# A change to a kernel

A Trainium2 kernel in raw Bass. Each change is traced through the code before it is run; then its result is given, and at the end why.

## The inputs

From the reference program:

~~~python
D_MODEL = 1024
BATCH = 1
SEQ = 512
DEPTH = 1
CHUNK = 64
D_MIX = D_MODEL
HEAD_DIM = 64
D_RWKV = D_MIX // 2
D_SB = D_MIX - D_RWKV
H_RWKV = D_RWKV // HEAD_DIM
H_SB = D_SB // HEAD_DIM
DECAY_LORA = 64
ICLR_LORA = 64
GATE_LORA = 128
VRES_LORA = 32
C_RWKV = 3 * D_RWKV + DECAY_LORA + ICLR_LORA + GATE_LORA
C_IN = C_RWKV + 3 * D_SB
SB_BLOCK = 128
N_EXPERTS = 32
TOP_K = 4
D_FF_EXPERT = D_MODEL
SWIGLU_ALPHA = 1.702
SWIGLU_LIMIT = 7.0
MOE_BLOCK = 128
NORM_EPS = 1e-6
GN_EPS = 1e-5 * HEAD_DIM
L2_EPS = 1e-12
CONV_WIDTH_A = D_MODEL // 2
CONV_K = 3
N_HEADS = 8
N_KV_GROUPS = 2
HEADS_PER_GROUP = N_HEADS // N_KV_GROUPS
ATTN_WIDTH = N_HEADS * HEAD_DIM
KV_WIDTH = N_KV_GROUPS * HEAD_DIM
CMP_BLOCK = 32
CMP_STRIDE = 16
SEL_BLOCK = 64
N_SEL = 16
WINDOW = 512
Q_BLOCK = 128
N_NSA_BRANCH = 3
ROPE_THETA = 10000.0
D_FF = 2816
N_MERGE = 2
EPS = 1e-6
NEG = -1e30
FORCE = 1e9
IN_COLS = sum(SPLIT_SIZES)
_drawn_inputs = setup_inputs
def setup_inputs(seed=0):
    out = dict(first_inputs(seed))
    for name, value in second_inputs(seed + 1).items():
        if name != "x":
            out[name + "_2"] = value
    return out
def setup_inputs(seed=0):
    import zlib
    import numpy as np
    out = dict(_drawn_inputs(seed))
    spreads = {}
    factors = {'norm1_g': 4.444,
     'decay_up': 2.854,
     'iclr_a0': 3.349,
     'k_k': 15.176,
     'lnx_w': 29.619,
     'lnx_b': 28.436,
     'q_norm_g': 6.024,
     'k_norm_g': 8.0,
     'sb_out_g': 18.217,
     'router_b': 15.018,
     'exp_b1': 8.0,
     'exp_b2': 25.41,
     'norm1_g_2': 3.165,
     'q_norm_g_2': 34.812,
     'k_norm_g_2': 34.208,
     'cmp_k_pe_2': 23.743,
     'cmp_v_pe_2': 33.072,
     'norm2_g_2': 15.36,
     'ffn_conv_b_2': 22.551,
     'norm2_g': 4.672}
    for name, (base, spread) in spreads.items():
        noise = np.random.default_rng([zlib.crc32(name.encode()), seed]).standard_normal(out[name].shape)
        drawn = base * np.exp(spread * noise) if base else spread * noise
        out[name] = jnp.asarray(drawn.astype(out[name].dtype))
    for name, factor in factors.items():
        out[name] = (out[name] * factor).astype(out[name].dtype)
    return out
~~~

## The kernel

This version passes the check below. Parts that the changes do not touch are left out, as marked.

~~~python
from contextlib import ExitStack
import numpy as np
import concourse.bass as bass
from concourse import mybir
ALU = mybir.AluOpType
ACT = mybir.ActivationFunctionType
AX = mybir.AxisListType
F32 = mybir.dt.float32
I32 = mybir.dt.int32
U32 = mybir.dt.uint32
BF16 = mybir.dt.bfloat16
P = 128
T = 512
D = 1024
KD = D // P
NT = T // P
HD = 64
NH = 8
EXPERTS = 32
TOP_K = 4
# ... lines 21 to 27 left out
TURN = float(2 * np.pi)
TURN_PARTS = (6.28125, float(np.float32(0.0019350051879882812)), float(np.float32(2 * np.pi - 6.28125 - 0.0019350051879882812)))
ROUNDER = 1.5 * 2.0 ** 23
PI_LOW = 3.1415925
DECAY_K = float(np.exp(-0.5))
# ... lines 33 to 36 left out
MAX_CHUNK = 4096
SLOTS = 6
QT4 = 4
SG = 32
GROUPS = 3
CAP = GROUPS * SG
MAX_PASS = -(-T // CAP)
# ... lines 44 to 59 left out
def constants():
# ... lines 61 to 64 left out
    row, col = i[:, None], i[None, :]
    put("ident", row == col)
    put("head_ones", row // HD == col // HD)
    put("ones", 1.0)
    put("neg_tri", -1.0 * (row >= col))
    put("neg_ones", -1.0)
    put("strict", row < col)
    put("incl", row <= col)
    put("incl_too", row <= col)
    put("sb_mask", np.where(row < col, 0.0, NEG))
    r64, c64 = row % HD, i[None, :HD]
# ... lines 76 to 80 left out
    put("hsel", np.concatenate([2 * n + row // HD == i[None, :16] for n in range(HEAD_TILES)], 1))
    put("iota", col)
    put("causal", np.where(col <= row, 0.0, NEG))
    end = np.arange(32) * CMP_STRIDE + CMP_BLOCK - 1
    ok = np.stack([end[None, :] <= (row + P * q) for q in range(4)], 1)
# ... lines 86 to 89 left out
    put("token", QT4 * np.concatenate([np.concatenate([i[:, None], np.full((P, 1), t * P)], 1) for t in range(NT)], 1))
    put("quarter", row // SG)
# ... lines 92 to 149 left out
    before = [[("gu", KF - 5, 3)] * 2, [("gu", KF - 3, 3)] * 2, [("fd", 0, 7), ("fd", 0, 3)], [("fd", 1, 7), ("fd", 1, 3)]]
# ... lines 151 to 156 left out
def loop_fills():
    ends, total = [], 0
    for key in LOOP_FILLS:
        total += 4 if key[0] == "mg" else KD
        ends.append(total)
    out, done = [], 0
    for p in range(PAIRS):
        done += loop_steps(p)
        out.append([k for k, e in zip(LOOP_FILLS, ends) if done - loop_steps(p) < e <= done])
    assert done == total
    return out
def program(nc, a, out):
# ... lines 169 to 205 left out
    with ExitStack() as ctx:
        def sb(name, shape, dt=F32):
            return ctx.enter_context(nc.sbuf_tensor(name, shape, dt))
        def sem(name):
            return ctx.enter_context(nc.semaphore(name))
        ring = sb("ring", [P, SLOTS * MAX_CHUNK])
# ... lines 212 to 215 left out
        arena = sb("arena", [P, 32 * T])
# ... lines 217 to 220 left out
        small = sb("small", [P, 132])
# ... lines 222 to 228 left out
        def A(i, n=1):
            return arena[:, i * T:(i + n) * T]
        def R(i, n=1):
# ... lines 232 to 236 left out
        tables_in, x_in, up_in = (sem(n) for n in ("tables_in", "x_in", "up_in"))
        slot_in = [sem(f"slot_in{s}") for s in range(SLOTS)]
        wo_in, moe_in = sem("wo_in"), sem("moe_in")
        ada_used = sem("ada_used")
        evac = [sem(f"evac{i}") for i in range(8)]
        filled = sem("filled")
        sq_ready, ss_done, rs_ready, h_ready = (sem(n) for n in ("sq_ready", "ss_done", "rs_ready", "h_ready"))
        tables_act, tables_dve, mod_mm, z_scaled = (sem(n) for n in ("tables_act", "tables_dve", "mod_mm", "z_scaled"))
        gates_lo, kk0_ready, kk2_ready, rk_ready, mid_ready, exp_ready = (sem(n) for n in (
            "gates_lo", "kk0_ready", "kk2_ready", "rk_ready", "mid_ready", "exp_ready"))
        prep_done = sem("prep_done")
        t1_mm, t1_sb, xn_mm, x_sb, xt_mm, xt_sb = (sem(n) for n in ("t1_mm", "t1_sb", "xn_mm", "x_sb", "xt_mm", "xt_sb"))
        inv_mm, inv_sb, am_mm, am_sb, y_sb, inverse_ready = (sem(n) for n in (
            "inv_mm", "inv_sb", "am_mm", "am_sb", "y_sb", "inverse_ready"))
        w_mm, w_sb, u_mm, u_sb, y_mm, s_mm, s_sb = (sem(n) for n in (
            "w_mm", "w_sb", "u_mm", "u_sb", "y_mm", "s_mm", "s_sb"))
        var_ready, std_ready, yn_ready = sem("var_ready"), sem("std_ready"), sem("yn_ready")
        mix_ready = sem("mix_ready")
        qk2_ready, qkn_ready = sem("qk2_ready"), sem("qkn_ready")
        l_mm, ln_ready, sp_ready, r_mm, r_masked, wt_ready, o_mm, o_sb = (sem(n) for n in (
            "l_mm", "ln_ready", "sp_ready", "r_mm", "r_masked", "wt_ready", "o_mm", "o_sb"))
        on_ready = sem("on_ready")
        dve_chain, act_chain = sem("dve_chain"), sem("act_chain")
        top_ready, eg_ready, route_ready, npass_ready = (sem(n) for n in (
            "top_ready", "eg_ready", "route_ready", "npass_ready"))
        w1_in = [sem(f"w1_in{k}") for k in range(KD)]
        w2_in = [sem(f"w2_in{q}") for q in range(QT4)]
        h2_out, rows_in, y_out, idx_used, y_free = (sem(n) for n in ("h2_out", "rows_in", "y_out", "idx_used", "y_free"))
        b1_in, w1_free, w2_free = (sem(n) for n in ("b1_in", "w1_free", "w2_free"))
        oh_ready, idx_mm, idx_f, idx_sb, gx_sb, glu_ready, lin_ready, sig_ready, act_ready = (sem(n) for n in (
            "oh_ready", "idx_mm", "idx_f", "idx_sb", "gx_sb", "glu_ready", "lin_ready", "sig_ready", "act_ready"))
# ... lines 268 to 275 stand in the diff
        cw_in = sem("cw_in")
        x2_ready, sums_ready = sem("x2_ready"), sem("sums_ready")
        scaled_ready = sem("scaled_ready")
        x2_tile, sq2_ready = sem("x2_tile"), sem("sq2_ready")
        qn_sq, qn_rt, q_ready, k_ready, kc_sq, kc_rt, kc_ready = (sem(n) for n in (
            "qn_sq", "qn_rt", "q_ready", "k_ready", "kc_sq", "kc_rt", "kc_ready"))
        cs_ready, cp_exp, cp_ready, co_mm, co_sb = (sem(n) for n in ("cs_ready", "cp_exp", "cp_ready", "co_mm", "co_sb"))
        s2_mm, mx_ready, p_ready, pt_mm, pt_sb, o2_mm, yb_ready = (sem(n) for n in (
            "s2_mm", "mx_ready", "p_ready", "pt_mm", "pt_sb", "o2_mm", "yb_ready"))
        hid_mm, hid_sb, kvc_mm = (sem(n) for n in ("hid_mm", "hid_sb", "kvc_mm"))
        mg_ready, conv_ready, silu_ready, out_sent = (sem(n) for n in ("mg_ready", "conv_ready", "silu_ready", "out_sent"))
# ... lines 287 to 304 left out
        hflat = hT[:, :, :].rearrange("p k t -> p (k t)")
# ... lines 306 to 312 left out
        LOW = [packed(hflat[:, g * T:(g + 1) * T]) for g in range(NT)]
        L21 = [packed(hflat[:, (4 + g) * T:(5 + g) * T]) for g in range(NT)]
# ... lines 315 to 318 left out
        am_first = hflat[:, 0:6 * T].rearrange("p (h n) -> p h n", h=NH)
        am_second = [x.rearrange("p (h n) -> p h n", h=4) for x in (A(28, 3), A(0, 3))]
        AM = lambda k, h: am_first[:, h, :] if k % 2 == 0 else am_second[h // 4][:, h % 4, :]
        W_sb = hflat[:, 6 * T:7 * T]
        U_sb = hflat[:, 7 * T:8 * T]
# ... lines 324 to 329 left out
        mids = small[:, 0:16].rearrange("p (c k) -> p c k", c=4)
        nmids = small[:, 16:32].rearrange("p (c k) -> p c k", c=4)
        emid = small[:, 32:48].rearrange("p (c k) -> p c k", c=4)
        dec = small[:, 48:64].rearrange("p (c k) -> p c k", c=4)
        omka = small[:, 64:68]
        omu = small[:, 68:68 + NZ]
        cond = small[:, 84:92]
        sigc = small[:, 92:100]
# ... lines 338 to 344 stand in the diff
        XG = A(2, 2)[:, 0:KD * CAP].rearrange("p (k s) -> p k s", k=KD)
        wide = lambda i: A(i, 2)[:, 0:GROUPS * 256].rearrange("p (s n) -> p s n", s=GROUPS)
        G = wide(4)
        SGM = wide(6)
        LIN = wide(8)
        aT2 = A(10, 2)[:, 0:GROUPS * 256]
        aT2k = aT2.rearrange("p (s t c i) -> p s t c i", s=GROUPS, t=QT4, c=2)
        GT = G.rearrange("p s (t r c) -> p (s t) c r", t=QT4, c=2)
        Y = wide(12)
        OH = A(22)[:, 0:256].bitcast(BF16)[:, 0:NT * P].rearrange("p (t s) -> p t s", t=NT)
        OH_ID = A(22)[:, 256:320].bitcast(BF16)[:, 0:NT * 2 * GROUPS].rearrange("p (t g i) -> p t g i", t=NT, g=GROUPS)
        SLOT_GROUP = A(23)[:, 0:136].rearrange("p (t e) -> p t e", t=NT)
        SLOT_IN = A(23)[:, 136:272].rearrange("p (t e) -> p t e", t=NT)
        hid_psum = psum[:, 0:GROUPS * T].rearrange("p (s i n) -> p s i n", s=GROUPS, i=2)
        token = small[:, 4:4 + NT].bitcast(BF16).rearrange("p (t i) -> p t i", t=NT)
        picks = A(27).rearrange("p (i e) -> p i e", e=EXPERTS)
        GATE_T = A(26)[0:EXPERTS, :]
        B1_ROWS = hflat[:, 0:T]
# ... lines 363 to 369 stand in the diff
        SEL = route[:, 128:256].rearrange("p (t e) -> p t e", t=NT)
        GATE = route[:, 256:384].rearrange("p (t e) -> p t e", t=NT)
        GTMP = route[:, 384:416]
        POS = route[:, 416:416 + 4 * 34].rearrange("p (t e) -> p t e", t=NT)
        TOPV = route[:, 552:584].rearrange("p (t e) -> p t e", t=NT)
        TOPF = route[:, 584:616].rearrange("p (t e) -> p t e", t=NT)
        TOPG = route[:, 616:632].rearrange("p (t e) -> p t e", t=NT)
# ... lines 377 to 383 stand in the diff
        slot_token = small[:, 8:8 + GROUPS].bitcast(U32)
        slot_f = small[:, 0:GROUPS]
        choice_at = small[:, 48:64]
# ... lines 387 to 392 stand in the diff
        q_tok = A(0, 4).rearrange("p (t n) -> p t n", t=NT)
        kv_tok = A(4, 4).rearrange("p (t n) -> p t n", t=NT)
        kv_pe = [[A(8), A(30)], [A(9), A(31)]]
        QT = A(10, 4).rearrange("p (c t) -> p c t", c=4)
        KselT, KwinT = A(14), A(15)
        yaT = A(16, 4).rearrange("p (c t) -> p c t", c=4)
# ... lines 399 to 440 left out
        place2, total = {}, [16 * sum(v == s for v in slot_of.values()) for s in range(SLOTS)]
        last_in = {}
        before = {}
        for n, (name, reader) in enumerate(chunks2):
# ... lines 445 to 449 left out
            total[s] += 16 * (2 if name == "kc" or name[0] == "fi" else 1)
            place2[name] = (s, total[s])
        for name, reader in down_loads():
            s = (4, 1)[name[1] % 2] + name[2]
            before[name] = reader
            total[s] += 16
            place2[name] = (s, total[s])
# ... lines 457 to 459 left out
        room = [hflat.rearrange("p (k t) -> p k t", t=HALF), A(KF, 10).rearrange("p (k t) -> p k t", t=HALF)]
# ... lines 461 to 521 left out
        def _(sp):
# ... lines 523 to 531 left out
            for (kind, i), s, after in loads:
                if after is not None and kind == "ada" and s == 2 or kind == "win" and type(after) is int:
                    sp.wait_ge(ada_used, after + 1)
                elif after is not None:
# ... lines 536 to 539 left out
                dst = ring[:, s * MAX_CHUNK:s * MAX_CHUNK + KD * width].rearrange("p (k n) -> p k n", k=KD)
                sp.dma_start(dst, src).then_inc(slot_in[s], 16)
# ... lines 542 to 559 left out
            sp.sem_inc(w1_free, QT4 * KD)
            sp.sem_inc(w2_free, QT4 * KD)
            def load_w1(it, e):
                for k in range(KD):
                    sp.wait_ge(w1_free, it * (QT4 * KD) + QT4 * (k + 1))
                    sp.dma_start(w1_slot(k), w1_d[bass.ds(e, 1), k].rearrange("o p n -> p (o n)")).then_inc(w1_in[k], 16)
            def load_w2(it, e):
                for q in range(QT4):
                    sp.wait_ge(w2_free, it * (QT4 * KD) + QT4 * (2 * q + 2))
                    sp.dma_start(w2_pair(q), w2_d[bass.ds(e, 1), q].rearrange("o p n -> p (o n)")).then_inc(w2_in[q], 16)
# ... lines 570 to 574 left out
            passes = sp.value_load(n_pass[0:1, 0:1], min_val=1, max_val=MAX_PASS)
            last = sp.value_load(n_pass[0:1, 1:2], min_val=EXPERTS - 1, max_val=MAX_PASS * EXPERTS - 1)
            load_w1(1, 1)
            with sp.Fori(0, last - 1) as i:
                load_w1(i + 2, (i + 2) % EXPERTS)
                load_w2(i + 1, (i + 1) % EXPERTS)
            load_w2(last, EXPERTS - 1)
            w_in2 = a["w_in_2"][0].rearrange("(k p) n -> p k n", p=P)
            w_fi = a["w_ffn_in_2"][0].rearrange("(k p) n -> p k n", p=P)
            w_fo = a["w_ffn_out_2"][0].rearrange("(k p) n -> p k n", p=P)
# ... lines 585 to 592 stand in the diff
                got = slot_in[place2[name][0]]
                if name == "q2":
                    sp.dma_start(slot2(name, KD, 512), w_in2[:, :, Q2:Q2 + 512]).then_inc(got, 16)
                elif name == "kv2":
                    sp.dma_start(slot2(name, KD, 512), w_in2[:, :, KV2:KV2 + 512]).then_inc(got, 16)
                elif name == "kc":
                    sp.dma_start(slot2(name, KD, 280)[:, :, 0:256], w_in2[:, :, KC:KC + 256]).then_inc(got, 16)
# ... lines 600 to 603 left out
                elif name in ("wa", "wb"):
                    sp.dma_start(slot2(name, 4, D), w_a if name == "wa" else w_b).then_inc(got, 16)
# ... lines 606 to 608 left out
                elif name[0] == "w_o":
                    sp.dma_start(slot2(name, 4, D), w_o[:, 4 * name[1]:4 * name[1] + 4, :]).then_inc(got, 16)
# ... lines 611 to 626 left out
                tile_evacuated(sp, ("fd", q, 2))
                sp.dma_start(o[:, 2 * q, :], xT[:, 2 * q, :]).then_inc(out_sent, 16)
            sp.wait_ge(out_sent, 16 * KD)
        @block.gpsimd
        def _(pool):
            pool.sem_inc(idx_used, 1)
            pool.sem_inc(y_free, 1)
# ... lines 634 to 639 stand in the diff
                pool.sem_inc(pool_turn, 1)
                for g in range(GROUPS):
                    pool.indirect_dma_start(XR[:, g, :], None, h2_quarters, bass.IndirectOffsetOnAxis(ap=slot_token[:, g:g + 1], axis=0))\
# ... lines 643 to 653 stand in the diff
            y_rows = y_d.rearrange("(e s i) n -> e s i n", s=GROUPS, i=SG)
# ... lines 655 to 674 stand in the diff
                src = a[name][0].rearrange("(i d) n -> d i n", d=HD)
                for g in range(2):
                    pool.dma_start(cmp_w1[j][g * HD:(g + 1) * HD, :, :], src).then_inc(cw_in, 16)
            for j, name in enumerate(("cmp_k_w2_2", "cmp_v_w2_2")):
                pool.dma_start(cmp_w2[j * HD:(j + 1) * HD, :], a[name][0]).then_inc(cw_in, 16)
        @block.scalar
        def _(act):
# ... lines 682 to 692 left out
            def root(stage):
                if stage != 2:
                    act.wait_ge(ss_done, (1, 2, None, 3)[stage])
                act.activation(rstd, bank[SS_BANK[stage]][:, :], ACT.Sqrt, scale=1.0 / D, bias=eps(0)).then_inc(rs_ready, 1)
# ... lines 697 to 752 left out
            act.activation(small[:, 32:48], small[:, 0:16], ACT.Exp, scale=-1.0).then_inc(exp_ready, 1)
# ... lines 754 to 846 left out
            for t in range(NT):
                for i in range(2):
                    take(("ht", t, i), h2_split[:, t, 4 * i:4 * i + 4], ACT.Copy,
                         bank[plan.bank(("ht", t, i))][:, :].rearrange("p (k q r) -> p k q r", k=4, q=QT4))
# ... lines 851 to 860 left out
            passes = act.value_load(n_pass[0:1, 0:1], min_val=1, max_val=MAX_PASS)
            def load_b1(e):
                rows = a["exp_b1"][0][bass.ds(e, 1), :].rearrange("o (m q x) -> o q m x", q=QT4, x=64)
                for q in range(QT4):
                    act.dma_start(B1_ROWS[q * SG:q * SG + 1].rearrange("p (m x) -> p m x", x=64), rows[:, q]).then_inc(b1_in, 16)
# ... lines 866 to 869 left out
            with act.Fori(0, passes) as j:
                load_b1(0)
                with act.Fori(0, EXPERTS - 1) as e:
# ... lines 873 to 879 left out
                act.wait_ge(mix_mm, j * (NT + KD) + (NT + KD))
# ... lines 881 to 981 left out
            def keep(m, n, dst, reader):
# ... lines 983 to 985 left out
                take(key, dst, ACT.Copy, bank[plan.bank(key)][:, 0:HALF])
# ... lines 987 to 1009 left out
        def _(dve):
# ... lines 1011 to 1023 left out
            def row(name):
# ... lines 1025 to 1029 left out
            def conv(dst, src, w, bias, signal=None):
                if bias is None:
                    link(dve.tensor_scalar(dst, src, w[2], None, ALU.mult))
                else:
                    link(dve.tensor_scalar(dst, src, w[2], bias, ALU.mult, ALU.add))
                link(dve.scalar_tensor_tensor(out=dst[:, 1:T], in0=src[:, 0:T - 1], scalar=w[1], in1=dst[:, 1:T], op0=ALU.mult, op1=ALU.add))
                ins = dve.scalar_tensor_tensor(out=dst[:, 2:T], in0=src[:, 0:T - 2], scalar=w[0], in1=dst[:, 2:T], op0=ALU.mult, op1=ALU.add)
                if signal is None:
# ... lines 1038 to 1040 left out
            def add_product(m, n, dst, kept):
# ... lines 1042 to 1045 left out
                dve.tensor_tensor(dst, kept[0], bank[b][:, 0:HALF], ALU.add).then_inc(evac[b], 1)
# ... lines 1047 to 1093 left out
            link(dve.tensor_copy(small[:, 120:124], u_pos[:, :]))
            ang, turns = trig[:, 128:256], trig[:, 256:384]
            for t in range(NT):
                ins = dve.tensor_scalar(ang[:, t * 32:(t + 1) * 32], const("inv_freq"), small[:, 120 + t:121 + t], None, ALU.mult)
# ... lines 1098 to 1221 left out
            dve.sem_inc(qkn_ready, HEAD_TILES)
# ... lines 1223 to 1284 left out
            def take_step(step):
                if step is None:
# ... lines 1287 to 1383 left out
            for t in range(NT):
                b = plan.bank(("lg", t))
                dve.wait_ge(filled, plan.at["lg", t] + 1)
                link_evac(dve.tensor_tensor(LG[:, t, :], bank[b][:, 0:EXPERTS], row("router_b"), ALU.add), ("lg", t))
# ... lines 1388 to 1390 left out
            dve.tensor_tensor(TOPG, TOPV[:, :, 0:TOP_K], TOPV[:, :, 0:1].to_broadcast([P, NT, TOP_K]), ALU.subtract).then_inc(top_ready, 1)
# ... lines 1392 to 1394 left out
            link(dve.tensor_copy(TOPF, top_idx[:, :, :]))
            every = const("expert")[:, None, :].to_broadcast([P, NT, EXPERTS])
            for r in range(TOP_K):
                ins = dve.tensor_tensor(PICK[r], every, TOPF[:, :, r:r + 1].to_broadcast([P, NT, EXPERTS]), ALU.is_equal)
            link(ins)
            dve.tensor_tensor(SEL, PICK[0], PICK[1], ALU.add)
            link(dve.tensor_tensor(GATE, PICK[2], PICK[3], ALU.add))
            link(dve.tensor_tensor(SEL, SEL, GATE, ALU.add))
# ... lines 1403 to 1406 left out
            link(dve.tensor_tensor(TOPG, TOPG, GSUM[:, :, None].to_broadcast([P, NT, TOP_K]), ALU.mult))
            for r in range(TOP_K):
                ins = dve.tensor_tensor(PICK[r], PICK[r], TOPG[:, :, r:r + 1].to_broadcast([P, NT, EXPERTS]), ALU.mult)
            link(ins)
            dve.tensor_tensor(GATE, PICK[0], PICK[1], ALU.add)
            link(dve.tensor_tensor(PICK[2], PICK[2], PICK[3], ALU.add))
            link_to(dve.tensor_tensor(GATE, GATE, PICK[2], ALU.add), route_ready)
            for t in range(NT):
                b = plan.bank(("pos", t))
                dve.wait_ge(filled, plan.at["pos", t] + 1)
                link_evac(dve.scalar_tensor_tensor(out=POS[:, t, 0:EXPERTS], in0=bank[b][:, 0:EXPERTS], scalar=1.0, in1=SEL[:, t, :],
                                                   op0=ALU.add, op1=ALU.mult), ("pos", t))
            link(dve.tensor_scalar(POS[:, :, 0:EXPERTS], POS[:, :, 0:EXPERTS], -1.0, None, ALU.add))
            link(dve.memset(POS[:, :, EXPERTS:EXPERTS + 2], -1.0))
# ... lines 1421 to 1423 left out
            link(dve.tensor_scalar(NPF[:, 1:2], NPF[:, 0:1], CAP + 0.5, 1.0, ALU.is_gt, ALU.add))
            for n in range(2, MAX_PASS):
                link(dve.scalar_tensor_tensor(out=NPF[:, 1:2], in0=NPF[:, 0:1], scalar=n * CAP + 0.5, in1=NPF[:, 1:2],
                                              op0=ALU.is_gt, op1=ALU.add))
            link(dve.tensor_scalar(NPF[:, 2:3], NPF[:, 1:2], float(EXPERTS), -1.0, ALU.mult, ALU.add))
            dve.tensor_copy(n_pass[:, :], NPF[:, 1:3]).then_inc(npass_ready, 1)
            dve.sem_inc(lin_ready, 1)
            dve.sem_inc(ye_sb, 1)
            dve.sem_inc(aT_sb, 1)
            dve.sem_inc(gx_sb, 1)
# ... lines 1434 to 1440 stand in the diff
                dve.stream_shuffle(B1_ALL, B1_ROWS, [0] * SG).then_inc(moe_chain, 1)
            def mark_slots(j, n):
                dve.wait_ge(idx_mm, j * LOOKS + n + 1)
                for t in range(NT):
                    dve.tensor_scalar(OH[:, t, :].rearrange("p (q s) -> p q s", q=QT4), const("iota", SG)[:, None, :].to_broadcast([P, QT4, SG]), SLOT_IN[:, t, bass.ds(n, 1)], None, ALU.is_equal)
                    ins = dve.scalar_tensor_tensor(out=OH_ID[:, t, :, :], in0=const("iota", GROUPS)[:, :, None].to_broadcast([P, GROUPS, 2]),
                                                   scalar=SLOT_GROUP[:, t, bass.ds(n, 1)], op0=ALU.is_equal, op1=ALU.mult,
                                                   in1=token[:, t, None, :].to_broadcast([P, GROUPS, 2]))
                ins.then_inc(oh_ready, 1)
            def split_slots(j):
                dve.tensor_scalar(SLOT_GROUP, POS, float(SG), None, ALU.is_ge).then_inc(choice_chain, 1)
                dve.wait_ge(choice_chain, j * CHOICE_LINKS + 1)
                dve.scalar_tensor_tensor(out=SLOT_GROUP, in0=POS, scalar=2.0 * SG, in1=SLOT_GROUP, op0=ALU.is_ge, op1=ALU.add).then_inc(choice_chain, 1)
                dve.wait_ge(choice_chain, j * CHOICE_LINKS + 2)
                dve.scalar_tensor_tensor(out=SLOT_IN, in0=SLOT_GROUP, scalar=-float(SG), in1=POS, op0=ALU.mult, op1=ALU.add).then_inc(choice_chain, 1)
                dve.wait_ge(choice_chain, j * CHOICE_LINKS + 3)
            def turn_rows(j, n):
                dve.wait_ge(rows_in, (j * LOOKS + n) * (16 * GROUPS) + 16 * GROUPS)
                dve.wait_ge(w1_free, (j * EXPERTS + n) * (QT4 * KD) + QT4 * KD)
                dve.transpose(XG.rearrange("p k (g s) -> p g k s", g=GROUPS), XR.rearrange("p g (k r) -> p g k r", k=KD)).then_inc(gx_sb, 1)
            def look_up(j, n):
                i = j * LOOKS + n
                dve.wait_ge(idx_mm, i + 2)
                dve.tensor_reduce(slot_f, bank[7][:, 0:2 * GROUPS].rearrange("p (g i) -> p g i", g=GROUPS), AX.X, ALU.add).then_inc(idx_f, 1)
# ... lines 1465 to 1467 left out
            def activations(j, e):
                it = j * EXPERTS + e
                dve.wait_ge(moe_chain, it * LINKS + 1)
                dve.wait_ge(aT_sb, it + 1)
                dve.wait_ge(w1_free, it * (QT4 * KD) + 2 * QT4 * KD)
                half = lambda i: (hid_psum[:, :, i, :], B1[:, None, i, :].to_broadcast([P, GROUPS, 256]))
                dve.tensor_tensor(G, *half(0), ALU.add).then_inc(moe_chain, 1)
                dve.wait_ge(moe_chain, it * LINKS + 2)
                dve.tensor_scalar(G, G, 7.0, None, ALU.min).then_inc(glu_ready, 1)
                dve.tensor_tensor(LIN, *half(1), ALU.add).then_inc(lin_ready, 1)
                dve.wait_ge(lin_ready, it + 2)
                dve.tensor_scalar(LIN, LIN, 7.0, -7.0, ALU.min, ALU.max).then_inc(moe_chain, 1)
                dve.wait_ge(moe_chain, it * LINKS + 3)
                dve.scalar_tensor_tensor(out=LIN, in0=LIN, scalar=1.0, in1=G, op0=ALU.add, op1=ALU.mult).then_inc(moe_chain, 1)
                dve.wait_ge(moe_chain, it * LINKS + 4)
                dve.wait_ge(sig_ready, it + 1)
                dve.tensor_tensor(G, LIN, SGM, ALU.mult).then_inc(act_ready, 1)
            def turn_activations(j, e):
                it = j * EXPERTS + e
                dve.wait_ge(act_ready, it + 1)
                dve.wait_ge(w2_free, it * (QT4 * KD) + QT4 * KD)
                dve.transpose(aT2.rearrange("p (m c i) -> p m c i", c=2, i=SG), GT).then_inc(aT_sb, 1)
            def take_rows(j, e):
                it = j * EXPERTS + e
                dve.wait_ge(w2_free, it * (QT4 * KD) + 2 * QT4 * KD)
                dve.wait_ge(y_free, it + 1)
                dve.tensor_copy(Y, psum[:, 3 * T:3 * T + GROUPS * 256].rearrange("p (s n) -> p s n", s=GROUPS)).then_inc(ye_sb, 1)
            by_tile = lambda x: x.rearrange("p (t r) -> p t r", t=NT)
            with dve.Fori(0, passes) as j:
# ... lines 1497 to 1500 left out
                turn_rows(j, 0)
                bias_arrived(j, 0)
                mark_slots(j, 2)
                spread_bias()
                turn_rows(j, 1)
                activations(j, 0)
                turn_activations(j, 0)
                look_up(j, 2)
                for t in range(NT):
                    for r in range(TOP_K):
                        ins = dve.scalar_tensor_tensor(out=picks[:, t * TOP_K + r, :], in0=const("expert"), scalar=TOPF[:, t, r:r + 1],
                                                       in1=POS[:, t, 0:EXPERTS], op0=ALU.is_equal, op1=ALU.mult)
                ins.then_inc(choice_chain, 1)
# ... lines 1514 to 1530 stand in the diff
                    turn_rows(j, e + 2)
                    activations(j, e + 1)
# ... lines 1533 to 1554 stand in the diff
                                             op0=ALU.mult, op1=ALU.add).then_inc(x2_tile, 1)
                dve.memset(GATE_T, 0.0)
                dve.tensor_scalar(POS, POS, -float(CAP), None, ALU.add).then_inc(passed, 1)
                dve.wait_ge(passed, j + 1)
            dve.sem_inc(x2_ready, 1)
            norm_plain(2, "norm1_g_2")
            for t in range(NT):
# ... lines 1562 to 1600 left out
            for t in range(NT):
# ... lines 1602 to 1606 left out
                link(dve.tensor_tensor(q, q, row("q_norm_g_2")[:, None, :].to_broadcast([P, 8, HD]), ALU.mult))
                src = q_tok[:, t, :].rearrange("p (j c d) -> p j c d", j=2, c=4)
                dst = q_tok[:, t, :].rearrange("p (c j d) -> p j c d", j=2, c=4)
                link_to(rotate(8, src[:, :, :, 0:32], src[:, :, :, 32:64], dst[:, :, :, 0:32], dst[:, :, :, 32:64], t), q_ready)
                k = kk_tok(t)
                link(dve.tensor_tensor(k, k, stats[:, t, 8:12].rearrange("p (b g) -> p b g", b=2)[:, :, :, None].to_broadcast([P, 2, 2, HD]), ALU.mult))
                g = row("k_norm_g_2")[:, HD:3 * HD].rearrange("p (b d) -> p b d", b=2)[:, :, None, :].to_broadcast([P, 2, 2, HD])
# ... lines 1614 to 1624 left out
            dve.tensor_tensor(halves(kcn), halves(kcn), row("k_norm_g_2")[0:N_CMP, None, 0:HD].to_broadcast([N_CMP, 2, HD]), ALU.mult)\
# ... lines 1626 to 1745 left out
            def sum_act(i):
# ... lines 1747 to 1756 left out
                for dst, x, y in ops:
                    dve.tensor_tensor(dst, x, y, ALU.subtract).then_inc(h_ready, 1)
# ... lines 1759 to 1810 left out
        def _(pe):
            mm = pe.matmul
            def turn(key, parts, rows=P):
                b = plan.bank(key)
                pe.wait_ge(evac[b], plan.turn(key))
                for c, x in enumerate(parts):
                    ins = pe.transpose(bank[b][0:rows, c * P:(c + 1) * P], x, ident)
                ins.then_inc(filled, 1)
            def fill(key, parts, cols=T, tiles_from=None):
# ... lines 1820 to 1822 left out
                dst = bank[b][:, 0:cols]
                for i, (l, r) in enumerate(parts):
                    if tiles_from is not None:
                        pe.wait_ge(h_ready, tiles_from + i + 1)
                    ins = mm(dst, l, r, start=(i == 0), stop=(i == len(parts) - 1))
# ... lines 1828 to 1962 left out
            def small_products(dst, left, right, signal):
                for h in range(NH):
                    for half in range(2):
                        ps = slice(HD * half, HD * half + HD)
                        ins = mm(dst[ps, h * HD:(h + 1) * HD], left[ps, h, :], right[ps, h, :], start=True, stop=True)
# ... lines 1968 to 2049 left out
            def do_step(step):
                if step is None:
# ... lines 2052 to 2079 left out
            def sums(h, kts):
                pe.wait_ge(sp_ready, h * NT + NT)
                for kt in kts:
                    dst = sb_sums(kt)
                    ins = mm(dst, const("neg_tri"), sb_e(h, kt), start=False, stop=True, skip_group_check=True)
                    for k2 in range(kt + 1, NT):
                        ins = mm(dst[:, (k2 - kt) * P:], const("neg_ones"), sb_e(h, k2), start=False, stop=True, skip_group_check=True)
# ... lines 2087 to 2173 left out
            for t in range(NT):
                ins = pe.transpose(bank[b][0:EXPERTS, t * P:(t + 1) * P], GATE[:, t, :], ident)
# ... lines 2176 to 2180 left out
            pe.sem_inc(idx_mm, 1)
            pe.wait_ge(npass_ready, 1)
            passes = pe.value_load(n_pass[0:1, 0:1], min_val=1, max_val=MAX_PASS)
            def number_slots(j, n):
                pe.wait_ge(oh_ready, j * LOOKS + (n + 1))
                for t in range(NT):
                    ins = mm(bank[7][:, 0:2 * GROUPS], OH[:, t, :], OH_ID[:, t, :, :],
                             start=(t == 0), stop=(t == NT - 1))
                ins.then_inc(idx_mm, 1)
            def hidden(j, e):
                it = j * EXPERTS + e
                pe.wait_ge(gx_sb, j * TURNS + (e + 2))
                pe.wait_ge(lin_ready, it + 1)
                for k in range(KD):
                    pe.wait_ge(w1_in[k], it * 16 + 16)
                    w = w1_slot(k).rearrange("p (m q x) -> p q m x", q=QT4, x=64)
                    for s in range(GROUPS):
                        for q in range(QT4):
                            ins = mm(bank[s][q * SG:(q + 1) * SG, :], XG[:, k, s * SG:(s + 1) * SG], w[:, q],
                                     start=(k == 0), stop=(k == KD - 1))
                            if s == GROUPS - 1:
                                ins.then_inc(w1_free, 1)
            def rows(j, e):
                it = j * EXPERTS + e
                pe.wait_ge(aT_sb, it + 2)
                pe.wait_ge(ye_sb, it + 1)
                for k in range(KD):
                    if k % 2 == 0:
                        pe.wait_ge(w2_in[k // 2], it * 16 + 16)
                    for s in range(GROUPS):
                        for q in range(QT4):
                            ins = mm(bank[3 + s // 2][q * SG:(q + 1) * SG, (s % 2) * 256:(s % 2 + 1) * 256], aT2k[:, s, k // 2, k % 2, :],
                                     w2_slot(k)[:, q * 256:(q + 1) * 256], start=(k == 0 and s != 1), stop=(k == KD - 1),
                                     skip_group_check=True)
                            if s == GROUPS - 1:
                                ins.then_inc(w2_free, 1)
            with pe.Fori(0, passes) as j:
                number_slots(j, 0)
                number_slots(j, 1)
# ... lines 2220 to 2230 stand in the diff
                for m in range(KD):
# ... lines 2232 to 2238 stand in the diff
                        if m == KD - 1 or t == NT - 1:
                            ins.then_inc(mix_mm, 1)
                for k in range(KD):
                    pe.wait_ge(sq2_ready, j * KD + (k + 1))
                    ins = mm(bank[SS_BANK[2]][:, :], ones, square2[:, k, :], start=(k == 0), stop=(k == KD - 1))
                ins.then_inc(mix_mm, 1)
# ... lines 2245 to 2325 left out
            def turn_compressed(t):
                pe.wait_ge(cp_ready, t + 1)
                for i in range(2):
                    turn(("cT", t, i), [crow[t % 2][:, (4 * i + c) * N_CMP:(4 * i + c + 1) * N_CMP] for c in range(4)], rows=N_CMP)
# ... lines 2330 to 2367 left out
            def loop_products():
                for key in LOOP_FILLS:
                    b = plan.bank(key)
                    if key[0] == "mg":
# ... lines 2372 to 2375 left out
                        w = slot2("wa", 4, D)
# ... lines 2377 to 2432 left out
            wb = slot2("wb", 4, D)
# ... lines 2434 to 2440 left out
            for m in range(KD):
                fill(("w_o", m), [(slot2(("w_o", k // 4), 4, D)[:, k % 4, m * P:(m + 1) * P], mix2(k)) for k in range(KD)])
# ... lines 2443 to 2496 left out
def kernel(**inputs):
# ... lines 2498 to 2523 left out
    a = {n: nc.dram_tensor(f"in_{n}", x.shape, mybir.dt.from_np(x.dtype), kind="ExternalInput").ap() for n, x in arrays.items()}
    out = nc.dram_tensor("out_0_dram", (D, T), F32, kind="ExternalOutput").ap()
# ... lines 2526 to 2528 left out
~~~

## The check

Each version is built for the chip and then run in the instruction-level simulator with its race detector on. The run must end, and the outputs must be finite and agree with the reference within bounds. A version can fail by a data race, a semaphore race, a deadlock, NaN or inf, wrong values, a read of memory that it has not written, or a refusal by the build. The simulator fills memory that was never written with NaN and refuses most reads of bytes that still belong to an earlier tile.

## Change 1, to the kernel above

~~~diff
--- before.py
+++ after.py
@@ -268,8 +268,9 @@
         aT_sb, ye_sb = (sem(n) for n in ("aT_sb", "ye_sb"))
         rows_ready, mix_mm, sum_ready, choice_chain, passed = (sem(n) for n in (
             "rows_ready", "mix_mm", "sum_ready", "choice_chain", "passed"))
-        yr_in = [sem(f"yr_in{t}") for t in range(NT - 1)]
-        yr_last = [sem(f"yr_last{r}") for r in range(TOP_K)]
+        yr_in = [sem(f"yr_in{t}") for t in range(NT)]
+        late_in = sem("late_in")
+        yr_last = [sem(f"yr_last{t}") for t in range(NT)]
         square2 = A(0, KD).rearrange("p (k t) -> p k t", k=KD)
         SS_BANK = (4, 0, 0, 4)
         moe_chain, pool_turn = sem("moe_chain"), sem("pool_turn")
@@ -338,7 +339,8 @@
         hsum = small[:, 100:108]
         h2_tok = A(0, 8).rearrange("p (t n) -> p t n", t=NT)
         h2_d = nc.dram_tensor("h2_rows", (T, D), F32).ap()
-        y_d = nc.dram_tensor("expert_rows", (EXPERTS * CAP, D), F32).ap()
+        y_d = nc.dram_tensor("expert_rows", ((EXPERTS - 2) * CAP, D), F32).ap()
+        y_late = [nc.dram_tensor(f"late_rows{i}", (CAP, D), F32).ap() for i in range(2)]
         XR = A(0, 2)[:, 0:GROUPS * 256].rearrange("p (g n) -> p g n", g=GROUPS)
         h2_quarters = h2_d.rearrange("t (q n) -> (t q) n", q=QT4)
         h2_split = h2_tok.rearrange("p t (q k r) -> p t k q r", q=QT4, k=KD)
@@ -363,7 +365,11 @@
         B1_ALL = hflat[:, T:2 * T]
         B1 = B1_ALL.rearrange("p (i n) -> p i n", i=2)
         B2 = hflat[0:EXPERTS, 4 * T:6 * T]
-        YR = [A(i, 2) for i in (14, 16, 18, 20, 0, 2, 4, 6, 8, 10, 12, 22, 24, 30, 14, 16)]
+        yr_room = [A(14, 2), A(16, 2), A(18, 2), A(20, 2), A(24, 2), A(30, 2), hflat[:, 2 * T:4 * T], hflat[:, 6 * T:8 * T]]
+        YR = yr_room + [yr_room[i] for i in (1, 2, 3, 5)] + [yr_room[6], yr_room[7], A(0, 2), A(2, 2)]
+        TOTAL = YR[::TOP_K]
+        YR_LATE = [[A(4, 2), A(6, 2), A(8, 2), yr_room[2]], [yr_room[3], yr_room[5], yr_room[7], A(0, 2)]]
+        LATE = (EXPERTS - 2, EXPERTS - 1)
         router_w = A(31)[:, 0:KD * EXPERTS].rearrange("p (k n) -> p k n", k=KD)
         route = A(28, 2)
         LG = route[:, 0:128].rearrange("p (t e) -> p t e", t=NT)
@@ -377,7 +383,7 @@
         GSUM = route[:, 632:636]
         PICK = [route[:, 640 + 128 * r:768 + 128 * r].rearrange("p (t e) -> p t e", t=NT) for r in range(3)] + [LG]
         NPF = route[:, 636:640]
-        LOOKS = EXPERTS + 2
+        LOOKS = EXPERTS + 1
         TURNS = EXPERTS + 1
         top_idx = sb("top_idx", [P, NT, 8], U32)
         n_pass = sb("n_pass", [P, 2], I32)
@@ -387,6 +393,9 @@
         choice_in = small[:, 64:80]
         choice_gate = small[:, 80:96]
         choice_row = small[:, 16:32].bitcast(U32)
+        late_at = small[:, 96:104].rearrange("p (t i) -> p t i", t=NT)
+        late_gate = small[:, 104:112].rearrange("p (t i) -> p t i", t=NT)
+        late_row = small[:, 112:120].bitcast(U32).rearrange("p (t i) -> p t i", t=NT)
         w1_slot = lambda k: ring[:, k * 2 * FF:(k + 1) * 2 * FF]
         w2_pair = lambda q: ring[:, KD * 2 * FF + q * 2 * D:KD * 2 * FF + (q + 1) * 2 * D]
         w2_slot = lambda k: w2_pair(k // 2)[:, (k % 2) * D:(k % 2 + 1) * D]
@@ -585,8 +594,8 @@
             w_a = a["w_a_out_2"][0].rearrange("(k p) n -> p k n", p=P)
             w_b = a["w_b_out_2"][0].rearrange("(k p) n -> p k n", p=P)
             w_o = a["w_o_2"][0].rearrange("(k p) n -> p k n", p=P)
-            for r in range(TOP_K):
-                sp.wait_ge(yr_last[r], passes * 16)
+            for t in range(NT):
+                sp.wait_ge(yr_last[t], passes * 16)
             for name, _ in chunks2:
                 if before[name]:
                     sp.wait_ge(filled, plan.at[before[name]] + 1)
@@ -634,6 +643,8 @@
             pool.wait_ge(h2_out, 16)
             pool.wait_ge(npass_ready, 1)
             passes = pool.value_load(n_pass[0:1, 0:1], min_val=1, max_val=MAX_PASS)
+            CHOICE_STEPS = 11
+            CHOICE_LINKS = CHOICE_STEPS + NT * (TOP_K + 1)
             def gather(j, n):
                 pool.wait_ge(idx_sb, j * LOOKS + (n + 1))
                 pool.wait_ge(gx_sb, j * TURNS + (n + 1))
@@ -643,11 +654,14 @@
                         .then_inc(rows_in, 16)
                 pool.wait_ge(rows_in, (j * LOOKS + n) * (16 * GROUPS) + 16 * GROUPS)
                 pool.sem_inc(idx_used, 1)
-            def store(j, e):
+            def store(j, e, rows=None):
                 pool.wait_ge(ye_sb, j * EXPERTS + (e + 2))
                 pool.sem_inc(pool_turn, 1)
                 for q in range(QT4):
-                    dst = y_rows[bass.ds(e, 1)][:, :, :, q * 256:(q + 1) * 256].rearrange("a s i n -> i (a s) n")
+                    if rows is None:
+                        dst = y_rows[bass.ds(e, 1)][:, :, :, q * 256:(q + 1) * 256].rearrange("a s i n -> i (a s) n")
+                    else:
+                        dst = rows.rearrange("(s i) n -> s i n", s=GROUPS)[:, :, q * 256:(q + 1) * 256].rearrange("s i n -> i s n")
                     pool.dma_start(dst, Y[q * SG:(q + 1) * SG]).then_inc(y_out, 16)
                 pool.wait_ge(y_out, j * (16 * QT4 * EXPERTS) + e * (16 * QT4) + 16 * QT4)
                 pool.sem_inc(y_free, 1)
@@ -655,20 +669,35 @@
             with pool.Fori(0, passes) as j:
                 for n in range(3):
                     gather(j, n)
-                with pool.Fori(0, EXPERTS - 1) as e:
+                with pool.Fori(0, EXPERTS - 2) as e:
                     gather(j, e + 3)
                     store(j, e)
-                store(j, EXPERTS - 1)
                 pool.wait_ge(rows_ready, j + 1)
                 pool.sem_inc(pool_turn, 1)
-                for i in range(NT * TOP_K):
-                    if i == 14:
-                        pool.wait_ge(sum_ready, j * NT + 1)
-                        pool.wait_ge(mix_mm, j * (NT + KD) + 1)
+                for t in range(NT):
+                    if t >= 2:
+                        pool.wait_ge(choice_chain, j * CHOICE_LINKS + CHOICE_STEPS + TOP_K * (t - 1))
+                        if t == 3:
+                            pool.wait_ge(gx_sb, j * TURNS + (EXPERTS + 2))
+                            pool.wait_ge(w1_free, (j * EXPERTS + EXPERTS) * (QT4 * KD) + QT4 * KD)
                         pool.sem_inc(pool_turn, 1)
-                    landed = yr_last[i % TOP_K] if i // TOP_K == NT - 1 else yr_in[i // TOP_K]
-                    pool.indirect_dma_start(YR[i], None, y_d, bass.IndirectOffsetOnAxis(ap=choice_row[:, i:i + 1], axis=0))\
-                        .then_inc(landed, 16)
+                    for r in range(TOP_K):
+                        i = t * TOP_K + r
+                        pool.indirect_dma_start(YR[i], None, y_d, bass.IndirectOffsetOnAxis(ap=choice_row[:, i:i + 1], axis=0))\
+                            .then_inc(yr_in[t], 16)
+                store(j, LATE[0], y_late[0])
+                pool.wait_ge(aT_sb, j * EXPERTS + (EXPERTS + 1))
+                pool.wait_ge(choice_chain, j * CHOICE_LINKS + CHOICE_STEPS + TOP_K * 3)
+                pool.sem_inc(pool_turn, 1)
+                for t in range(NT):
+                    pool.indirect_dma_start(YR_LATE[0][t], None, y_late[0], bass.IndirectOffsetOnAxis(ap=late_row[:, t, 0:1], axis=0))\
+                        .then_inc(late_in, 16)
+                store(j, LATE[1], y_late[1])
+                pool.wait_ge(choice_chain, j * CHOICE_LINKS + CHOICE_STEPS + TOP_K * NT)
+                pool.sem_inc(pool_turn, 1)
+                for t in range(NT):
+                    pool.indirect_dma_start(YR_LATE[1][t], None, y_late[1], bass.IndirectOffsetOnAxis(ap=late_row[:, t, 1:2], axis=0))\
+                        .then_inc(yr_last[t], 16)
                 pool.wait_ge(passed, j + 1)
             pool.wait_ge(x2_ready, 1)
             for j, name in enumerate(("cmp_k_w1_2", "cmp_v_w1_2")):
@@ -1434,7 +1463,8 @@
             dve.wait_ge(npass_ready, 1)
             passes = dve.value_load(n_pass[0:1, 0:1], min_val=1, max_val=MAX_PASS)
             LINKS = 4
-            CHOICE_LINKS = 8 + NT * (TOP_K - 1)
+            CHOICE_STEPS = 11
+            CHOICE_LINKS = CHOICE_STEPS + NT * (TOP_K + 1)
             def bias_arrived(j, e):
                 dve.wait_ge(b1_in, (j * EXPERTS + e) * (16 * QT4) + 16 * QT4)
             def spread_bias():
@@ -1514,17 +1544,26 @@
                 dve.wait_ge(choice_chain, j * CHOICE_LINKS + 4)
                 dve.tensor_reduce(choice_at, picks, AX.X, ALU.add).then_inc(choice_chain, 1)
                 dve.wait_ge(choice_chain, j * CHOICE_LINKS + 5)
-                dve.tensor_scalar(choice_in, choice_at, 0.0, float(CAP - 1), ALU.max, ALU.min).then_inc(choice_chain, 1)
+                dve.tensor_scalar(choice_in, choice_at, 0.0, float(CAP - 1), ALU.max, ALU.min)
+                dve.tensor_scalar(late_at, POS[:, :, LATE[0]:LATE[1] + 1], 0.0, float(CAP - 1), ALU.max, ALU.min).then_inc(choice_chain, 1)
                 dve.wait_ge(choice_chain, j * CHOICE_LINKS + 6)
                 dve.scalar_tensor_tensor(out=by_tile(GTMP[:, 0:NT * TOP_K]), in0=TOPF[:, :, 0:TOP_K], scalar=float(CAP),
                                          in1=by_tile(choice_in), op0=ALU.mult, op1=ALU.add)
+                dve.tensor_copy(late_row, late_at)
+                dve.tensor_tensor(late_gate, late_at, POS[:, :, LATE[0]:LATE[1] + 1], ALU.is_equal)
                 dve.tensor_tensor(choice_gate, choice_in, choice_at, ALU.is_equal).then_inc(choice_chain, 1)
                 dve.wait_ge(choice_chain, j * CHOICE_LINKS + 7)
-                dve.tensor_copy(choice_row, GTMP[:, 0:NT * TOP_K])
+                dve.tensor_scalar(choice_row, GTMP[:, 0:NT * TOP_K], float(LATE[0] * CAP - 1), None, ALU.min)
+                dve.tensor_tensor(late_gate, late_gate, GATE[:, :, LATE[0]:LATE[1] + 1], ALU.mult)
                 dve.tensor_tensor(by_tile(choice_gate), by_tile(choice_gate), TOPG, ALU.mult).then_inc(choice_chain, 1)
                 dve.wait_ge(choice_chain, j * CHOICE_LINKS + 8)
+                dve.tensor_scalar(by_tile(choice_in), TOPF[:, :, 0:TOP_K], LATE[0] - 0.5, None, ALU.is_lt).then_inc(choice_chain, 1)
+                dve.wait_ge(choice_chain, j * CHOICE_LINKS + 9)
+                dve.tensor_tensor(choice_gate, choice_gate, choice_in, ALU.mult).then_inc(choice_chain, 1)
+                dve.wait_ge(choice_chain, j * CHOICE_LINKS + 10)
                 dve.sem_inc(rows_ready, 1)
-                with dve.Fori(0, EXPERTS - 1) as e:
+                dve.sem_inc(choice_chain, 1)
+                with dve.Fori(0, EXPERTS - 2) as e:
                     bias_arrived(j, e + 1)
                     mark_slots(j, e + 3)
                     spread_bias()
@@ -1533,22 +1572,37 @@
                     take_rows(j, e)
                     turn_activations(j, e + 1)
                     look_up(j, e + 3)
-                take_rows(j, EXPERTS - 1)
+                def add_row(t, n, row, gate, done):
+                    if n == 0:
+                        ins = dve.tensor_scalar(TOTAL[t], row, gate, None, ALU.mult)
+                    else:
+                        ins = dve.scalar_tensor_tensor(out=TOTAL[t], in0=row, scalar=gate, in1=TOTAL[t], op0=ALU.mult, op1=ALU.add)
+                    ins.then_inc(done, 1)
+                def sum_rows(t):
+                    dve.wait_ge(yr_in[t], j * (16 * TOP_K) + 16 * TOP_K)
+                    for r in range(TOP_K):
+                        if r:
+                            dve.wait_ge(choice_chain, j * CHOICE_LINKS + CHOICE_STEPS + t * TOP_K + r)
+                        add_row(t, r, YR[t * TOP_K + r], choice_gate[:, t * TOP_K + r:t * TOP_K + r + 1], choice_chain)
+                bias_arrived(j, LATE[1])
+                sum_rows(0)
+                spread_bias()
+                sum_rows(1)
+                turn_rows(j, EXPERTS)
+                activations(j, LATE[1])
+                take_rows(j, LATE[0])
+                turn_activations(j, LATE[1])
+                sum_rows(2)
+                sum_rows(3)
+                take_rows(j, LATE[1])
+                dve.wait_ge(late_in, j * (16 * NT) + 16 * NT)
+                dve.wait_ge(choice_chain, j * CHOICE_LINKS + CHOICE_STEPS + NT * TOP_K)
                 for t in range(NT):
-                    if t < NT - 1:
-                        dve.wait_ge(yr_in[t], j * (16 * TOP_K) + 16 * TOP_K)
-                    total = YR[t * TOP_K]
-                    for r in range(TOP_K):
-                        if t == NT - 1:
-                            dve.wait_ge(yr_last[r], j * 16 + 16)
-                        gate = choice_gate[:, t * TOP_K + r:t * TOP_K + r + 1]
-                        if r == 0:
-                            ins = dve.tensor_scalar(total, total, gate, None, ALU.mult)
-                        else:
-                            dve.wait_ge(choice_chain, j * CHOICE_LINKS + (8 + t * (TOP_K - 1) + r))
-                            ins = dve.scalar_tensor_tensor(out=total, in0=YR[t * TOP_K + r], scalar=gate, in1=total,
-                                                           op0=ALU.mult, op1=ALU.add)
-                        ins.then_inc(choice_chain if r < TOP_K - 1 else sum_ready, 1)
+                    add_row(t, TOP_K, YR_LATE[0][t], late_gate[:, t, 0:1], choice_chain)
+                for t in range(NT):
+                    dve.wait_ge(yr_last[t], j * 16 + 16)
+                    dve.wait_ge(choice_chain, j * CHOICE_LINKS + CHOICE_STEPS + NT * TOP_K + t + 1)
+                    add_row(t, TOP_K + 1, YR_LATE[1][t], late_gate[:, t, 1:2], sum_ready)
                 for m in range(KD):
                     dve.wait_ge(mix_mm, j * (NT + KD) + (NT + m))
                     dve.scalar_tensor_tensor(out=xT[:, m, :], in0=bank[m][:, :], scalar=mod[:, 40 + m:41 + m], in1=xT[:, m, :],
@@ -2220,11 +2274,13 @@
                 pe.wait_ge(idx_sb, j * LOOKS + 2)
                 hidden(j, 0)
                 number_slots(j, 2)
-                with pe.Fori(0, EXPERTS - 1) as e:
+                with pe.Fori(0, EXPERTS - 2) as e:
                     hidden(j, e + 1)
                     rows(j, e)
                     pe.wait_ge(idx_sb, j * LOOKS + e + 3)
                     number_slots(j, e + 3)
+                hidden(j, EXPERTS - 1)
+                rows(j, EXPERTS - 2)
                 rows(j, EXPERTS - 1)
                 pe.wait_ge(moe_in, 32)
                 pe.wait_ge(ye_sb, j * EXPERTS + (EXPERTS + 1))
@@ -2232,7 +2288,7 @@
                     mm(bank[m][:, :], B2[:, m * P:(m + 1) * P], GATE_T, start=True, stop=True)
                 for t in range(NT):
                     pe.wait_ge(sum_ready, j * NT + (t + 1))
-                    total = YR[t * TOP_K]
+                    total = TOTAL[t]
                     for m in range(KD):
                         ins = mm(bank[m][:, t * P:(t + 1) * P], total[:, m * P:(m + 1) * P], ident, start=False, stop=True,
                                  skip_group_check=True)
~~~

### Trace

1. Hunks in order.
- Semaphores: `yr_in` becomes 4, `late_in` is new, `yr_last` is per tile.
- DRAM: `y_d` shrinks to 30*96 = 2880 rows; two `y_late` tensors of 96 rows are new.
- Room: `YR`, `TOTAL`, `YR_LATE` and `LATE` = (30, 31) replace the old list.
- `LOOKS` goes from 34 to 33.
- `small[:, 96:120]` gets `late_at`, `late_gate` and `late_row`.
- SP waits on the four new `yr_last`.
- Pool: the expert loop has 30 trips, row gathers are split over tiles with waits at t>=2, then come two late stores with four gathers each.
- DVE: `CHOICE_LINKS` = 11+20 = 31, the choice math is longer, the loop has 30 trips, and the tail interleaves `sum_rows` with expert 31.
- PE: the loop has 30 trips, the tail is unrolled, and `TOTAL[t]` is read.

2. `choice_chain`, pass 0. `split_slots` gives 3, `picks` 4, the reduce 5, the clamps 6, the `choice_gate` compare 7, the `TOPG` product 8, the `is_lt` 9, the masking product 10, and `sem_inc` 11. `sum_rows` adds 16, reaching 27, and the first late loop adds 4, reaching 31. The last late loop signals `sum_ready` four times. 31 equals `CHOICE_LINKS`, so pass 1 starts at the right base.

3. Lookups and turns. Gathers n=0..2 and e+3 for e=0..29 reach n=32, which is 33 = `LOOKS`. `number_slots` and `mark_slots` also end at 32. Turns cover 0, 1, e+2 up to 31, then `turn_rows(j, EXPERTS)`: 33 = `TURNS`. POS has 34 columns, so column 32 is in range.

4. Does the tail deadlock? After the loop, `gx_sb` is 1+32 = 33 and `lin_ready` is 1+31 = 32; `hidden(j,31)` needs exactly 33 and 32. `turn_rows(j,32)` needs `w1_free` >= 32*32+32 = 1056, met when hidden 31 ends. `rows(30)` needs `aT_sb` >= 32, and turns 0..30 plus the seed give 32. `take_rows(30)` needs `y_free` >= 31, and the seed plus 30 stores give 31. `take_rows(31)` needs 32, from `store(j, LATE[0], ...)`, which follows the tile 3 gathers. Those need chain 19, `gx_sb` 34 and `w1_free` 1056, all reached before `sum_rows(3)`. `store(31)` needs `ye_sb` 33, the seed plus 32 takes. No cycle appears.

5. Values and bounds. An index for expert 30 or 31 is capped by `float(LATE[0] * CAP - 1)` = 2879, the last row of `y_d`, and its gate is zeroed through `is_lt` 29.5. Late gates compare `late_at` with POS: -1 clamps to 0 and differs, so the gate is 0. The 30 looped stores fill `y_d` and finish through `y_out` before any choice gather; each late tensor is likewise stored before its gathers. Both bounds hold.

6. Room of the gathered rows.
- Rooms: 0=A14, 1=A16, 2=A18, 3=A20, 4=A24, 5=A30, 6=hflat[2T:4T], 7=hflat[6T:8T].
- Tile 0: `YR[0..3]` = A14, A16, A18, A20.
- Tile 1: `YR[4..7]` = A24, A30, hflat 2T, hflat 6T.
- Tile 2: rooms (1,2,3,5) = A16, A18, A20, A30.
- Tile 3: hflat 2T, hflat 6T, A0, A2.

7. Are the earlier readers of tile 2's room finished? Pool waits `CHOICE_STEPS + TOP_K * (t - 1)`, which for t=2 is 11+4 = 15. Value 15 comes from the last add of `sum_rows(0)`. That frees A16, A18 and A20. The fourth gather, i=11, writes A30, which is `YR[5]`, tile 1's row r=1. It is read by the add whose increment takes the chain from 16 to 17. Chain 15 therefore says nothing about that read.

8. Could another wait cover it? Between that wait and the i=11 gather, Pool runs only `pool.sem_inc(pool_turn, 1)` and gathers; the extra `gx_sb` and `w1_free` waits are under `if t == 3`. On DVE, `sum_rows(0)` is followed by `spread_bias()` and then `sum_rows(1)`, which waits `yr_in[1]` >= 64. That semaphore covers the arrival of i=5 and does not hold i=11 back. Nor does Pool wait on `yr_in[1]` before i=11, so two gathers write A30 with no completion wait between them. The Trainium skill's DMA page says that two DMAs through the same engine or queue are not ordered and that the completion semaphore is the means. Both the write/write pair and the DVE read against the write are open.

9. Tile 3: the wait is 11+8 = 19, the end of `sum_rows(1)`, so hflat 2T and 6T are free. A0 (XR) is covered by `gx_sb` >= 34, the last turn, and A2 (XG) by `w1_free` 1056. These close.

10. Late gathers. `YR_LATE[0]` uses A4, A6, A8 (G, SGM, LIN) and A18. `aT_sb` >= 33 follows the transpose reading G of expert 31, whose producer read LIN and SGM; chain 23 ends tile 2's use of A18. `YR_LATE[1]` uses A20, A30, hflat 6T and A0, all last read by chain 27, which Pool waits for. The adds wait for `late_in` 64 and each `yr_last[t]` 16. SP's ring reload follows `yr_last`, after expert 31's store.

11. Small columns 96:120 overlap `sigc` and `hsum`; their readers are in lines left out. The DVE temporaries are ordered: `choice_in` is overwritten only after chain 8, past both its readers.

12. Weighing: counts, indices and the tail's progress hold. The A30 overlap is present in every pass on every path, since the wait value is four while the needed read is the sixth sum step. No printed line orders the i=11 gather after the tile 1 add, or after gather i=5. A race detector should report this before wrong values matter; a lucky timing could still give right sums. The forecast is a data race on A(30, 2).

Verdict before the run: it fails with a data race (chance of passing: 6 in 100).

### Result

The version failed with a data race.

~~~text
RaceCondition: Single-core race (core 0)
WRITE(arena) without proper synchronization with prior op WRITE(arena) that updates yr_in1 to 32, but this WRITE only waited on yr_in1 >= 0. Both are SDMA packets (numbered per (queue, engine) ring, over the whole run, in the order their producers registered them): prior is packets on SWDGE queue 0 (qPoolDynamic) engines 0,1,2,3,4,5,6,7,8,9,10,11,12,13,14,15 (#224 on engine 0); current is packets on SWDGE queue 0 (qPoolDynamic) engines 0,1,2,3,4,5,6,7,8,9,10,11,12,13,14,15 (#230 on engine 0): same ring (engine 0), but no packet from #224 up to (not including) #230 carries DMB or WB, and a bit  [cut]
Prior Instruction I-580 :  PL DMACopy out=[dt.float32@arena_set+15360:[[16384, 128], [1, 1024]]] in=[dt.float32@expert_rows_set:[[1024, 2880], [1, 1024]], dt.uint32@small_set+21:[[132, 128], [1, 1]], R[Pool_last_index_578]] queue=qPoolDynamic mode=Copy oob_is_err=True cce_op=AluOpType.bypass single_packet=False ant_dge_precooked=False  update:S[yr_in1]+=16
Current Instruction I-604 :  PL DMACopy out=[dt.float32@arena_set+15360:[[16384, 128], [1, 1024]]] in=[dt.float32@expert_rows_set:[[1024, 2880], [1, 1024]], dt.uint32@small_set+27:[[132, 128], [1, 1]], R[Pool_last_index_602]] queue=qPoolDynamic mode=Copy oob_is_err=True cce_op=AluOpType.bypass single_packet=False ant_dge_precooked=False  update:S[yr_in2]+=16
~~~

## Trying a fix

Steps 7 and 8 found it. Offset 15360 is 30 * 512, A(30, 2); `small_set+21` (I-580) and `small_set+27` (I-604) are choices 5 and 11. `yr_in1` to 32 is I-580's update. The cut line leaves the cure standing: Pool needs chain 17, not 15.

~~~diff
--- before.py
+++ after.py
@@ -677,5 +677,5 @@
                 for t in range(NT):
                     if t >= 2:
-                        pool.wait_ge(choice_chain, j * CHOICE_LINKS + CHOICE_STEPS + TOP_K * (t - 1))
+                        pool.wait_ge(choice_chain, j * CHOICE_LINKS + CHOICE_STEPS + (TOP_K + 2, 2 * TOP_K)[t - 2])
                         if t == 3:
                             pool.wait_ge(gx_sb, j * TURNS + (EXPERTS + 2))
~~~

Chain 17 is the add that reads `YR[5]`, after DVE waited `yr_in[1]` >= 64, so it orders both the earlier write and the read before choice 11. Tile 3 keeps 19. The new wait adds no cycle: `sum_rows(1)` needs only tile 1's gathers, already issued. What remains is a fault hidden so far, likeliest in left-out readers of `small[:, 96:120]` or of hflat. The recounted late rooms and counts favour a pass. Chance of passing: 83 in 100.

The patched version passed the check.

The run confirms that chain 17 clears the report and that the tail ends; the patched version was not run on a chip. The patch cures the fault. Choices 8 to 10 wait for two adds that choice 11 alone needs; a wait just before r == 3 was another place. "needs only tile 1's gathers" is too narrow: `sum_rows(1)` also stands behind `bias_arrived(j, LATE[1])` and `sum_rows(0)`. The risk named for `small` and hflat rested on left-out lines.

## Why change 1 failed

A room may be written again once the waits cover every earlier read of that room and every earlier write, directly or because a covered read's own wait covers it. Even within one ring a later write is not ordered after an earlier one.

Before the change, choices 0 to 13 had fourteen separate rooms; choices 14 and 15 reused two, behind waits on `sum_ready` and `mix_mm`.

By these rules a chip could be harmed too: row 11 can replace row 5 before it is added (not run).

The trace in hindsight. Steps 7 and 8 decided it, and both hold. The message names the write/write pair; the read against the write is not named there, but follows from the same lines. Step 9 is short on A2: `turn_rows(j, EXPERTS)` writes XG after `w1_free` 1056, and it is `gx_sb` >= 34 that covers that write. In the simulator the tile 3 and late gathers of the patched version raise no report. Step 11 rests on left-out lines for the readers of `sigc` and `hsum`; the pass raises no report there.

To carry over. When a change lets gathers reuse a pool of buffers, match every reused buffer to its own last reader and check that the waits before that buffer's gather cover this read, the write that it read and any write after it, since one entry here belonged to tile 1 while the wait covered only tile 0.
